# A change to a kernel

A Trainium2 kernel in Tile. Each change is traced through the code before it is run; then its result is given, and at the end why.

## The inputs

From the reference program:

~~~python
D_MODEL = 1024
BATCH = 1
SEQ = 1024
DEPTH = 1
GRID_W = 64
CTX_LEN = 256
N_MIXERS = 2
RMS_EPS = 1e-6
S5_GROUP = 16
S5_GROUPS = D_MODEL // S5_GROUP
S5_STATE = 64
S5_DT_MIN = 1e-3
S5_DT_MAX = 1e-1
SSD_EXPAND = 2
SSD_D_INNER = SSD_EXPAND * D_MODEL
SSD_HEAD_DIM = 64
SSD_HEADS = SSD_D_INNER // SSD_HEAD_DIM
SSD_GROUPS = 8
SSD_STATE = 128
SSD_CONV = 5
SSD_CHUNK = 128
SSD_CONV_CH = SSD_D_INNER + 2 * SSD_GROUPS * SSD_STATE
SSD_PROJ = SSD_D_INNER + SSD_CONV_CH + 2 * SSD_HEADS
SSD_DT_MIN = 1e-3
SSD_DT_MAX = 1e-1
N_EXPERTS = 16
N_EXPERT_GROUPS = 4
EXPERTS_PER_GROUP = N_EXPERTS // N_EXPERT_GROUPS
TOP_K = 2
D_EXPERT = 512
F32 = jnp.float32
kernel_name = 'hybrid_s5_ssd_moe_prefix_dit'
~~~

The reference program's inputs, by name, type and shape:

~~~text
x: float32 [1, 1024, 1024]
c: float32 [1, 1024]
ctx: float32 [1, 256, 1024]
c_ctx: float32 [1024]
mod_w: float32 [1, 1024, 6144]
mod_b: float32 [1, 6144]
norm1_g: float32 [1, 1024]
norm2_g: float32 [1, 1024]
final_g: float32 [1024]
s5_lam_re: float32 [1, 2, 64, 64]
s5_lam_im: float32 [1, 2, 64, 64]
s5_log_dt: float32 [1, 2, 64]
s5_b_re: float32 [1, 64, 64, 16]
s5_b_im: float32 [1, 64, 64, 16]
s5_c_re: float32 [1, 64, 16, 64]
s5_c_im: float32 [1, 64, 16, 64]
s5_d: float32 [1, 1024]
s5_glu_w: float32 [1, 1024, 2048]
s5_glu_b: float32 [1, 2048]
ssd_in_w: float32 [0, 1024, 6208]
ssd_conv_w: float32 [0, 5, 4096]
ssd_conv_b: float32 [0, 4096]
ssd_dt_bias: float32 [0, 2, 32]
ssd_a_log: float32 [0, 2, 32]
ssd_d: float32 [0, 32]
ssd_norm_g: float32 [0, 2048]
ssd_out_w: float32 [0, 2048, 1024]
router_w: float32 [1024, 16]
router_b: float32 [16]
moe_w1: float32 [1, 16, 1024, 512]
moe_w3: float32 [1, 16, 1024, 512]
moe_w2: float32 [1, 16, 512, 1024]
~~~

## The kernel

This version passes the check below. Parts that the changes do not touch are left out, as marked.

~~~python
import math
from contextlib import ExitStack
import concourse.bass as bass
import concourse.tile as tile
from concourse import mybir
from concourse._compat import with_exitstack
F32 = mybir.dt.float32
F16 = mybir.dt.float16
I32 = mybir.dt.int32
AF = mybir.ActivationFunctionType
ALU = mybir.AluOpType
PSUM = bass.MemoryType.PSUM
DRAM = bass.MemoryType.DRAM
P = 128
D = 1024
NG = 64
T = 8
NB = 8
NBATCH = NG // NB
CH = 128
CC = 32
CS = CC + CH
NE = 16
FE = 512
MAGIC = 12582912.0
TWO_PI = 2.0 * math.pi
WS = 64.0
ORDER = ("C X H Ra MB MO SX T1 GT E LX Y W",
         "U Rb C X H TG T0 K GTR Y MM",
         "GLO C X H Rc MB MO SX T1 GT E LX Y W",
         "U C X H TG T0 K Y MM")
F0 = 4
FB = (2, 3, 3)
EPS = 1e-6
def _split(v, bits):
    m, e = math.frexp(v)
    s = 2.0 ** bits
    return math.ldexp(round(m * s) / s, e)
@with_exitstack
def hybrid_kernel(ctx, tc, x, xu, ctxs, cc, mod_w, mod_b, mbn, n2g, fg, lam_re, lam_im, log_dt,
                  b_ri, c_ri, d_rep, glu_w, glu_b, router_w, router_b, w1, w3, w2, out):
    nc = tc.nc
    V, S, G, PE = nc.vector, nc.scalar, nc.gpsimd, nc.tensor
    def tt(o, a, b, op, eng=None):
        (eng or V).tensor_tensor(out=o, in0=a, in1=b, op=op)
    def ts(o, a, s1, s2, op0, op1=None, eng=None):
        if op1 is None:
            (eng or V).tensor_scalar(o, a, s1, None, op0=op0)
        else:
            (eng or V).tensor_scalar(o, a, s1, s2, op0=op0, op1=op1)
    def stt(o, a, s, b, op0, op1):
        V.scalar_tensor_tensor(out=o, in0=a, scalar=s, in1=b, op0=op0, op1=op1)
    def rsqrt(pool, o, v, n, w, nm):
        it = pool.tile([P, w], I32, tag="rsi", name=f"rsi{nm}")
        a = pool.tile([P, w], F32, tag="rsa", name=f"rsa{nm}")
        ts(it[:n], v.bitcast(I32), 1, None, ALU.arith_shift_right)
        ts(it[:n], it[:n], -1.0, 1597463007.0, ALU.mult, ALU.add)
        y = it[:n].bitcast(F32)
        for i in range(3):
            tt(a[:n], y, y, ALU.mult)
            stt(a[:n], a[:n], -0.5, v, ALU.mult, ALU.mult)
            d = o if i == 2 else y
            stt(d, a[:n], 1.5, y, ALU.add, ALU.mult)
    def bc(ap, dims):
        return bass.AP(tensor=ap.tensor, offset=ap.offset, ap=[list(ap.ap[0])] + dims)
    ctx.enter_context(tc.manual_schedule())
    dr = ctx.enter_context(tc.tile_pool(name="dr", bufs=1, space=DRAM))
    cp = ctx.enter_context(tc.tile_pool(name="cp", bufs=1))
    rawp = ctx.enter_context(tc.tile_pool(name="rawp", bufs=1))
    rawt = [rawp.tile([P, 2048], F32, name=f"raw{i}") for i in range(4)]
    nld = [0]
    def ld(name):
        nld[0] += 1
        return rawt[(nld[0] - 1) % 4]
    ident = cp.tile([P, P], F32, name="ident")
    ii = cp.tile([P, P], I32, name="ii")
    G.iota(ii, pattern=[[1, P]], base=0, channel_multiplier=-1)
    ts(ident, ii, 0.0, None, ALU.is_equal)
    tri = cp.tile([P, P], F16, name="tri")
    ts(tri, ii, 0.0, None, ALU.is_gt)
    ones = cp.tile([P, P], F16, name="ones")
    V.memset(ones, 1.0)
    lst = cp.tile([P, P], I32, name="lst")
    dst = cp.tile([P, P], I32, name="dst")
    nei = cp.tile([P, NE], I32, name="nei")
    nki = cp.tile([P, NE], I32, name="nki")
    jsel = [cp.tile([P, P], F32, name=f"jsel{i}") for i in range(2)]
    modd = dr.tile([2, 6 * D], F32, name="modd")
    TW = D + 2
    tokd = dr.tile([D, TW], F32, name="tokd")
    x1d = dr.tile([D + P, D], F32, name="x1d")
    gstack = ExitStack()
    gtp = gstack.enter_context(tc.tile_pool(name="gtp", bufs=1))
    gT = [gtp.tile([P, NBATCH, 2, 4, CH], F16, name=f"gT{i}") for i in range(2)]
    with ExitStack() as sx:
        mp = sx.enter_context(tc.tile_pool(name="mp", bufs=1))
        px = sx.enter_context(tc.tile_pool(name="px", bufs=2, space=PSUM))
        pm_ = sx.enter_context(tc.tile_pool(name="pm", bufs=1, space=PSUM))
        pz = sx.enter_context(tc.tile_pool(name="pz", bufs=2, space=PSUM))
        pyy = sx.enter_context(tc.tile_pool(name="pyy", bufs=1, space=PSUM))
        def mbank(name):
            return pz.tile([P, 512], F32, tag="m", name=name)
        bb = mp.tile([P, NG, 2, 16], F32, name="bb")
        cr = mp.tile([P, NG, 2, 16], F32, name="cr")
        wg = [mp.tile([P, T, NG], F32, name=f"wg{i}") for i in range(3)]
        wy = [mp.tile([P, T, NG], F32, name=f"wy{i}") for i in range(2)]
        m8 = mp.tile([P, NG], F32, name="m8")
        f8 = mp.tile([P, NG], F32, name="f8")
        gs = mp.tile([P, 4, NG], F32, name="gs")
        rr = mp.tile([P, CS], F32, name="rr")
        dk = mp.tile([P, 16, 16], F32, name="dk")
        ij = mp.tile([P, CS], F32, name="ij")
        hpi = mp.tile([P, 1], F32, name="hpi")
        sc = mp.tile([P, 8, 32], F32, name="sc")
        G.memset(sc[:, :, 2:], 0.0)
        bpads = [mp.tile([P, 4, 2, 32], F32, name=f"bpad{i}") for i in range(3)]
        NX = 2 + D // P
        def mod_load(part, kb):
            wt = ld(f"mw{part}_{kb}")
            nc.sync.dma_start(wt, mod_w[kb * P:(kb + 1) * P, part * 2048:(part + 1) * 2048])
            return wt
        def mod_mm(part, kb, wt, pm):
            for j in range(4):
                PE.matmul(pm[32 * j:32 * j + 32, :], sc[:, kb, :], wt[:, j * 512:(j + 1) * 512],
                          start=(kb == 0), stop=(kb == 7), tile_position=(0, 32 * j))
        def mod_bias(part):
            bt = rawp.tile([P, 512], F32, tag="mb", bufs=1, name=f"mb{part}")
            st["mb", part] = bt
            for j in range(4):
                nc.sync.dma_start(bt[32 * j:32 * j + 32, :],
                                  bass.AP(tensor=mod_b.tensor, offset=mod_b.offset + part * 2048 + j * 512, ap=[[0, 32], [1, 512]]))
        def mod_out(part, pm):
            bt = st.pop(("mb", part))
            tt(bt, pm, bt, ALU.add)
            for j in range(4):
                o0 = part * 2048 + j * 512
                nc.sync.dma_start(modd[0:1, o0:o0 + 512], bt[32 * j:32 * j + 1, :])
        with tc.tile_pool(name="dp", bufs=1) as dp:
            cnt = [0]
            def tmp(n=NG):
                cnt[0] += 1
                return dp.tile([P, n], F32, name=f"dt{cnt[0]}")
            lr, li, ldt = tmp(), tmp(), tmp()
            ccs = dp.tile([P, 8, 2], F32, name="ccs")
            dre = dp.tile([P, 16], F32, name="dre")
            em = dp.tile([P, 16], F32, name="em")
            mbt = mp.tile([P, 24], F32, name="mbt")
# ... lines 148 to 153 left out
            br = dp.tile([P, NG, 2, 16], F32, name="br")
# ... lines 155 to 160 left out
            xst = [dp.tile([P, 2, D], F32, name="xst")]
# ... lines 162 to 169 left out
            pm0 = pm_.tile([P, 512], F32, tag="pm", name="pm0")
            for kb in range(4):
                mod_mm(0, kb, cw[kb], pm0)
                cw.append(mod_load(0, kb + 4))
            G.iota(ij, pattern=[[1, CS]], base=0, channel_multiplier=0, allow_small_or_imprecise_dtypes=True)
            pi_ = dp.tile([P, 1], I32, name="pi_")
            G.iota(pi_, pattern=[[1, 1]], base=0, channel_multiplier=1)
            for bp in bpads:
                G.memset(bp, 0.0)
            def pcolf(op, v):
                a = dp.tile([P, 1], I32, name=f"pi{op}{v}")
                b = mp.tile([P, 1], F32, name=f"pf{op}{v}")
                ts(a, pi_, v, None, op)
                V.tensor_copy(b, a)
                return b
            mc, mg = mp.tile([P, 16], F32, name="mc"), mp.tile([P, 8], F32, name="mg")
            p7, p15 = pcolf(ALU.bitwise_and, 7), pcolf(ALU.bitwise_and, 15)
# ... lines 187 to 191 left out
            def vexp(o, y, n):
                k, r, p, yc = tmp(n), tmp(n), tmp(n), tmp(n)
                ki = dp.tile([P, n], I32, name=f"ki{cnt[0]}")
# ... lines 195 to 210 left out
            vexp(me, ee, 2 * NG)
            V.tensor_copy(m8, me[:, NG:])
            mag = me[:, :NG]
            th, k, r = tmp(), tmp(), tmp()
# ... lines 215 to 236 left out
            pw = [dp.tile([P, 9, NG], F32, name=f"pw{i}") for i in range(2)]
# ... lines 238 to 248 left out
            v1, v2 = tmp(4 * NG), tmp(4 * NG)
            def power(lo, n):
                m = lo - 1
                w = n * NG
                xr, xi = pw[0][:, 1:1 + n], pw[1][:, 1:1 + n]
# ... lines 254 to 258 left out
                tt(a2, xi, bi_, ALU.mult)
                tt(pw[0][:, lo:lo + n], a1, a2, ALU.subtract)
                tt(a1, xr, bi_, ALU.mult)
                tt(a2, xi, br_, ALU.mult)
                tt(pw[1][:, lo:lo + n], a1, a2, ALU.add)
            tt(t1, lr, lr, ALU.mult)
            tt(t2, li, li, ALU.mult)
# ... lines 266 to 276 left out
            def b16(a):
                return bc(a, [[1, NG], [0, 16]])
            power(2, 1)
            power(3, 2)
            power(5, 4)
            F, B_ = slice(0, 64), slice(64, 128)
            for i in range(2):
                sg = -1.0 if i else 1.0
                S.activation(wg[i][F], pw[i][F, 7::-1], AF.Copy)
                S.activation(wg[i][B_], pw[i][B_, 0:8], AF.Copy)
# ... lines 287 to 289 left out
            u1 = dp.tile([P, NG, 16], F32, name="u1")
            u2 = dp.tile([P, NG, 16], F32, name="u2")
# ... lines 292 to 297 left out
            acc = mp.tile([P, NX], F32, name="acc")
            def stat(q):
                for i in range(2):
                    S.activation(xst[q][:, i], xst[q][:, i], AF.Square, accum_out=acc[:, 2 * q + i:2 * q + i + 1])
# ... lines 302 to 306 left out
        wk = sx.enter_context(tc.tile_pool(name="wk", bufs=1))
        NQ = NG // 4
        st = {}
        def load_x(Q):
            xq = wk.tile([P, 4, CS], F32, tag="xq", bufs=2, name=f"xq{Q}")
            nc.sync.dma_start(xq, xu[Q].rearrange("p (g c) -> p g c", g=4))
            st["x", Q] = xq
        def b1(a, ri, g0):
            return bc(a[:, g0, ri], [[32, 4], [0, T], [1, 16]])
        def wb(a, g0):
            return bc(a[:, 0, g0:g0 + 1], [[1, 4], [NG, T], [0, 16]])
        def tab_g(Q, eng):
            pr = [wk.tile([P, 4, T * 16], F32, tag=f"G{i}", name=f"G{Q}_{i}") for i in range(4)]
            for i, (ri, w) in enumerate(((0, 0), (1, 2), (0, 1), (1, 0))):
                tt(pr[i].rearrange("p g (s k) -> p g s k", k=16), b1(bb, ri, 4 * Q), wb(wg[w], 4 * Q), ALU.mult, eng)
            st["pr", Q] = pr
        def tab_y(Q, ri, eng):
            if ri == 0:
                st["Y", Q] = wk.tile([P, 4, 2, 10, 16], F32, tag="Y", bufs=4, name=f"Y{Q}")
            ye = st["Y", Q]
            ya = wk.tile([P, 4, T, 16], F32, tag="ya", name=f"ya{Q}_{ri}")
            tt(ya, b1(cr, 0, 4 * Q), wb(wy[ri], 4 * Q), ALU.mult, eng)
            tt(ye[:, :, ri, 1:9], b1(cr, 1, 4 * Q), wb(wy[1 - ri], 4 * Q), ALU.mult, eng)
            tt(ye[:, :, ri, 1:9], ya, ye[:, :, ri, 1:9], ALU.subtract if ri else ALU.add, eng)
        def edges(Q):
            ye, bp = st["Y", Q], bpads[Q % 3]
            for ri in range(2):
                S.activation(ye[:, :, ri, 0::9], bc(cr[:, 4 * Q, ri], [[32, 4], [0, 2], [1, 16]]), AF.Copy, scale=-1.0 if ri else 1.0)
            for d in range(2):
                hs = slice(64 * d, 64 * d + 64)
                S.activation(bp[hs, :, :, 16 * d:16 * d + 16], bb[hs, 4 * Q:4 * Q + 4], AF.Copy)
        def prep_gt(Q):
            pr = st.pop(("pr", Q))
            gt = wk.tile([P, 4, 2, P], F32, tag="GT", bufs=2, name=f"GT{Q}")
            for ri in range(2):
                pb = mbank(f"pgt{Q}_{ri}")
                for i in range(4):
                    for a in range(2):
                        PE.matmul(pb[:, i * P:(i + 1) * P], pr[2 * ri + a][:, i], ident, is_transpose=True,
                                  start=(a == 0), stop=(a == 1))
                S.activation(gt[:, :, ri], pb.rearrange("p (g m) -> p g m", g=4), AF.Copy)
            st["GT", Q] = gt
        def mtiles(Q):
            st["M", Q] = wk.tile([P, 4, P], F32, tag="M", bufs=3, name=f"M{Q}")
        def prep_k(Q):
            ye, bp = st["Y", Q], bpads[Q % 3]
            ks = wk.tile([P, 160], F32, tag="ks", name=f"ks{Q}")
# ... lines 354 to 364 left out
            Kd = dr.tile([4, 2, 16, 160], F32, name=f"Kd{Q}")
            Ld = dr.tile([16, 4, 15, 16], F32, name=f"Ld{Q}")
            Md = dr.tile([T, 64, P], F32, name=f"Md{Q}")
# ... lines 368 to 370 left out
            nc.sync.dma_start(Md.rearrange("s q m -> q s m"),
                              bass.AP(tensor=Ld.tensor, offset=Ld.offset + 7 * 16, ap=[[240, 64], [-16, T], [1, P]]))
            if ("M", Q) not in st:
                mtiles(Q)
            nc.sync.dma_start(st["M", Q], Md.rearrange("s (k g) m -> (s k) g m", g=4))
        def rot_t(b):
            sn = wk.tile([P, 8, 2, CS], F32, tag="sn", bufs=2, name=f"sn{b}")
            co = wk.tile([P, 8, CS], F32, tag="co", bufs=2, name=f"co{b}")
            st["rot", b] = sn, co
        def rot_a(b):
            if ("rot", b) not in st:
                rot_t(b)
            sn, co = st["rot", b]
            for g in range(8):
                S.activation(sn[:, g, 0], ij, AF.Identity, scale=f8[:, 8 * b + g:8 * b + g + 1])
        def rot_b(b):
            sn, co = st["rot", b]
            return [lambda: ts(co, sn[:, :, 0], MAGIC, None, ALU.add),
                    lambda: stt(sn[:, :, 0], co, -MAGIC, sn[:, :, 0], ALU.add, ALU.subtract)]
        def rot_c(b):
            sn, co = st["rot", b]
            S.activation(co, sn[:, :, 0], AF.Abs)
            S.activation(sn[:, :, 1], sn[:, :, 0], AF.Sin, scale=TWO_PI)
            S.activation(sn[:, :, 0], sn[:, :, 0], AF.Sin, scale=-TWO_PI)
            S.activation(co, co, AF.Sin, scale=-TWO_PI, bias=hpi)
        RS = {0: rot_a, 2: rot_b, 3: rot_c}
        def scale_x(Q):
            xq = st["x", Q]
            tt(xq, xq, bc(rr, [[0, 4], [1, CS]]), ALU.mult, G)
        def prep_u(Q):
            g0 = 4 * Q
            xq = st.pop(("x", Q))
            u = wk.tile([P, 4, CC + CS], F32, tag="U", bufs=3, name=f"U{Q}")
            for i in range(4):
                S.activation(u[:, i, CC:CS], xq[:, i, CC:], AF.Identity,
                             scale=gs[:, 1, g0 + i:g0 + i + 1], bias=gs[:, 0, g0 + i:g0 + i + 1])
            uc = wk.tile([P, 4, CC], F32, tag="uc", name=f"uc{Q}")
            st["U", Q] = u
            def ctx_scale():
                tt(uc, xq[:, :, 0:CC], bc(gs[:, 3, g0:g0 + 1], [[1, 4], [0, CC]]), ALU.mult)
            def ctx_shift():
                tt(bc(u, [[CC + CS, 4], [CS, 2], [1, CC]]), bc(uc, [[CC, 4], [0, 2], [1, CC]]),
                   bc(gs[:, 2, g0:g0 + 1], [[1, 4], [0, 2], [0, CC]]), ALU.add)
            return [ctx_scale, ctx_shift]
        def x_mm(n):
            Q, h = divmod(n, 2)
            gt, u = st["GT", Q], st["U", Q]
            xb = px.tile([P, 2, 512], F32, tag="x", name=f"xb{n}")
            for i in range(2):
                gl = 2 * h + i
                for ri in range(2):
                    o = xb[:, i, ri * CS:(ri + 1) * CS]
                    PE.matmul(o[0:64], gt[:, gl, ri, 0:64], u[:, gl, 0:CS], start=True, stop=True, tile_position=(0, 0))
                    PE.matmul(o[64:128], gt[:, gl, ri, 64:128], u[:, gl, CS + CC - 1:CC - 1:-1],
                              start=True, stop=True, tile_position=(0, 64))
            st["X", n] = xb[:, :, :2 * CS].rearrange("p i (r c) -> p i r c", r=2)
        def chain(n, fills):
            lo = CC - 1
            a = n + 1 if n + 1 < 2 * NQ else None
            z = n if n >= 0 else None
            def tabs(m):
                sn, co = st["rot", m // 4]
                return sn, co, 2 * (m % 4)
            def scan(k):
                if a is not None:
                    ri, i = divmod(k, 2)
                    V.tensor_tensor_scan(xa[:, i, ri], bc(m8[:, 2 * a + i:2 * a + i + 1], [[0, CS]]), xa[:, i, ri], 0.0,
                                         op0=ALU.mult, op1=ALU.add)
            if a is not None:
                xa = st["X", a]
                sna, coa, ga = tabs(a)
                r2 = wk.tile([P, 2, 2, CS], F32, tag="r2", name=f"r2_{a}")
                tt(r2, xa[:, :, ::-1], sna[:, ga:ga + 2], ALU.mult)
                tt(xa, xa, bc(coa[:, ga], [[CS, 2], [0, 2], [1, CS]]), ALU.mult)
            if z is not None:
                sv = st.pop(("X", z))[:, :, :, lo:lo + CH]
                snz, coz, gz = tabs(z)
                hq = wk.tile([P, 2, 2, CH], F32, tag="hq", bufs=2, name=f"hq{z}")
                q2 = wk.tile([P, 2, 2, CH], F32, tag="q2", name=f"q2_{z}")
                tt(q2, sv[:, :, ::-1], snz[:, gz:gz + 2, ::-1, lo:lo + CH], ALU.mult)
            if a is not None:
                tt(xa, xa, r2, ALU.add)
            if z is not None:
                tt(hq, sv, bc(coz[:, gz, lo:], [[CS, 2], [0, 2], [1, CH]]), ALU.mult)
            scan(0)
            if z is not None:
                tt(hq, hq, q2, ALU.add)
                st["hq", z] = hq
            scan(1)
            if fills:
                fills.pop(0)()
            scan(2)
            if fills:
                fills.pop(0)()
            scan(3)
            while fills:
                fills.pop(0)()
        def hcopy(n):
            hq = st.pop(("hq", n))
            hf = wk.tile([P, 2, 2, CH], F32, tag="hf", bufs=1, name=f"hf{n}")
            S.activation(hf[0:64], hq[0:64], AF.Copy)
            S.activation(hf[64:128], hq[64:128, :, :, ::-1], AF.Copy)
            st["hf", n] = hf
        def y_mm(n):
            Q, h = divmod(n, 2)
            b, gb = Q // 2, 4 * (Q % 2) + 2 * h
            hf, u, ye, mt_ = st.pop(("hf", n)), st["U", Q], st["Y", Q], st["M", Q]
            yb = pyy.tile([P, 512], F32, tag="y", name=f"y{n}")
            for i in range(2):
                yo = yb[:, i * P:(i + 1) * P]
                PE.matmul(yo, u[:, 2 * h + i, CC:CS], mt_[:, 2 * h + i], start=True, stop=False)
                for ri in range(2):
                    PE.matmul(yo, hf[:, i, ri], ye[:, 2 * h + i, ri, 1:9].rearrange("p t k -> p (t k)"),
                              start=False, stop=(ri == 1))
            if n % 4 == 0:
                st["gx"] = wk.tile([P, T, P], F32, tag="gx", name=f"gx{b}")
            gx = st["gx"]
            S.activation(gx[:, :, gb * 16:(gb + 2) * 16].rearrange("p t (g k) -> p g t k", k=16),
                         yb[:, :256].rearrange("p (g t k) -> p g t k", g=2, t=T), AF.Gelu_apprx_tanh)
        def g_tr(b):
            gx = st["gx"]
            for q in range(2):
                pb = mbank(f"pgx{b}_{q}")
                for i in range(4):
                    PE.transpose(pb[:, i * P:(i + 1) * P], gx[:, 4 * q + i], ident)
                pv = pb.rearrange("p (t c) -> p t c", t=4)
                S.activation(gT[q][:, b, 0], pv, AF.Copy)
                st["pgx", b, q] = pv
        def g_lo(b):
            return [lambda q=q: tt(gT[q][:, b, 1], st.pop(("pgx", b, q)), gT[q][:, b, 0], ALU.subtract) for q in range(2)]
        for Q in range(2):
            load_x(Q)
        mtiles(0)
        ee_ = wk.tile([P, 2, 8, 16], F32, tag="gx", name="ee_")
# ... lines 505 to 528 left out
        rn = mp.tile([P, NX], F32, name="rn")
        rsqrt(mp, rn, acc, P, NX, "x")
        rm = wk.tile([P, NX, 16], F32, tag="uc", name="rm")
        tt(rm, bc(rn, [[1, NX], [0, 16]]), bc(mc, [[0, NX], [1, 16]]), ALU.mult)
        pr_ = mbank("prr")
        PE.matmul(pr_[:, :CS], es_.rearrange("p s k -> p (s k)"), rm.rearrange("p j c -> p (j c)"), start=True, stop=True)
        V.tensor_copy(rr, pr_[:, :CS])
        rot_c(0)
        scale_x(0)
        mod_mm(0, 7, cw[7], pm0)
        m0 = rawp.tile([P, 512], F32, tag="mb", bufs=1, name="m0")
# ... lines 540 to 543 left out
        gv = mp.tile([P, 2, 2, 8], F32, name="gv")
# ... lines 545 to 547 left out
        gm_ = wk.tile([P, 32, 8], F32, tag="ya", name="gm_")
        tt(gm_, bc(gv, [[1, 32], [0, 8]]), bc(mg, [[0, 32], [1, 8]]), ALU.mult)
        pg = mbank("pg")
        PE.matmul(pg[:, :4 * NG], ek.rearrange("p s k -> p (s k)"), gm_.rearrange("p v g -> p (v g)"), start=True, stop=True)
        V.tensor_copy(gs.rearrange("p v g -> p (v g)"), pg[:, :4 * NG])
        for f in prep_u(0):
            f()
        x_mm(0)
        scale_x(1)
        load_x(2)
        wts_ = [mod_load(1, i) for i in range(2)]
        edges(1)
        prep_gt(1)
        prep_k(1)
        fills = []
        def task(k, n):
            h, Q = n % 2, n // 2
            b = n // 4 + 1
            if k == "C" and n < 2 * NQ:
                chain(n, fills)
            elif k == "X" and n < 2 * NQ - 2:
                x_mm(n + 2)
            elif k == "H" and 0 < n <= 2 * NQ:
                hcopy(n - 1)
            elif k == "Y" and 0 < n <= 2 * NQ:
                y_mm(n - 1)
            elif k in ("Ra", "Rb", "Rc") and n >= 0 and b < NBATCH:
                fills.extend({"Ra": rot_a, "Rb": rot_b, "Rc": rot_c}[k](b) or [])
            elif k == "MB" and Q in (3, 7):
                mod_bias(1 + Q // 4)
            elif k == "MO" and Q in (4, 8):
                mod_out(Q // 4, pmx[0])
            elif k == "SX" and 1 < Q + 2 < NQ:
                scale_x(Q + 2)
            elif k == "TG" and Q + 3 < NQ:
                tab_g(Q + 3, G)
            elif k == "T0" and Q + 3 < NQ:
                tab_y(Q + 3, 0, G)
            elif k == "T1" and Q + 2 < NQ:
                tab_y(Q + 2, 1, G)
            elif k == "K" and n > 0 and Q + 2 < NQ:
                prep_k(Q + 2)
            elif k == "GT" and Q + 2 < NQ:
                prep_gt(Q + 2)
            elif k == "E" and Q + 2 < NQ:
                edges(Q + 2)
            elif k == "U" and Q + 2 < NQ:
                fills.extend(prep_u(Q + 2))
            elif k == "LX" and Q + 3 < NQ:
                load_x(Q + 3)
            elif k == "GTR" and n >= 5:
                g_tr(n // 4 - 1)
            elif k == "GLO" and n >= 6:
                fills.extend(g_lo((n - 1) // 4 - 1))
            elif k == "W" and 0 <= Q + 1 < 8 and h == 0:
                if Q < 8 and Q % 4 == 0:
                    pmx[0] = pm_.tile([P, 512], F32, tag="pm", name=f"pm{1 + Q // 4}")
                if Q < 7:
                    wts_.extend(mod_load(1 + (Q + 1) // 4, 2 * ((Q + 1) % 4) + i) for i in range(2))
            elif k == "MM" and 0 <= Q < 8:
                for i in range(2):
                    mod_mm(1 + Q // 4, 2 * (Q % 4) + i, wts_.pop(0), pmx[0])
        pmx = [None]
        for n in range(-1, 2 * NQ + 2):
            for k in ORDER[n % 4].split():
                task(k, n)
        for f in g_lo(NQ // 2 - 1):
            f()
    pieces = [(nm, hf) for nm in ("w1", "w3", "w2") for hf in range(2)]
    srcs = {"w1": (w1, 8), "w3": (w3, 8), "w2": (w2, 4)}
    def load_raw(e, i, eng=None):
        nm, hf = pieces[i]
        src, kb = srcs[nm]
        k2 = kb // 2
        (eng or nc.sync).dma_start(rawt[i].rearrange("p (k f) -> p k f", k=k2),
                          src[e, hf * k2 * P:(hf + 1) * k2 * P].rearrange("(k p) f -> p k f", p=P))
# ... lines 624 to 626 left out
    def w8(a, k):
        return a.rearrange("p (k f) -> p k f", k=k)
    W = [{}, {}]
    for nm, t_ in (("w1", gT[0]), ("w3", gT[1])):
        fl = t_.rearrange("p b h t c -> p (b h t c)")
        W[0][nm] = [w8(fl[:, i * 4096:(i + 1) * 4096], 8) for i in range(2)]
    def split(e, i, q, pool=False):
        nm, hf = pieces[i]
        o = hf * 2048 + q * 1024
        hi, lo = [a.rearrange("p k f -> p (k f)")[:, o:o + 1024] for a in W[e % 2][nm]]
        rw_ = rawt[i][:, q * 1024:(q + 1) * 1024]
        S.activation(hi, rw_, AF.Copy, scale=WS)
        if pool:
            ts(rw_, rw_, WS, None, ALU.mult, eng=G)
            tt(lo, rw_, hi, ALU.subtract, G)
        else:
            stt(lo, rw_, WS, hi, ALU.mult, ALU.subtract)
    with ExitStack() as sx:
        gwp = sx.enter_context(tc.tile_pool(name="gwp", bufs=1))
        gp = sx.enter_context(tc.tile_pool(name="gp", bufs=1))
        gl2 = sx.enter_context(tc.tile_pool(name="gl2", bufs=2))
        pzz = sx.enter_context(tc.tile_pool(name="pzz", bufs=2, space=PSUM))
        pmm = sx.enter_context(tc.tile_pool(name="pmm", bufs=3, space=PSUM))
        pac = sx.enter_context(tc.tile_pool(name="pac", bufs=1, space=PSUM))
        def mbank(name):
            return pmm.tile([P, 512], F32, tag="m", name=name)
        raws = {}
        def glu_load(h, j):
            raws[h, j] = ld(f"graw{h}_{j}")
            nc.sync.dma_start(raws[h, j].rearrange("p (k f) -> p k f", k=2), glu_w[h, 2 * j:2 * j + 2].rearrange("k p f -> p k f"))
        for j in range(4):
            glu_load(0, j)
        def brow(name, src, off, n=D, pool=None, tag=None):
            t_ = (pool or gp).tile([P, n], F32, name=name, **({"tag": tag} if tag else {}))
            nc.sync.dma_start(t_, bass.AP(tensor=src.tensor, offset=src.offset + off, ap=[[0, P], [1, n]]))
            return t_
        hold = {}
        def load_xr(t):
            xr = gl2.tile([P, D], F32, tag="xr", name=f"xr{t}")
            nc.sync.dma_start(xr, xv_[t])
            hold["x", t] = xr
        gw = [[gwp.tile([P, 8, 2, 512], F16, name=f"gw{h}_{i}") for i in range(2)] for h in range(2)]
        def glu_split(h, kb):
            r_ = raws[h, kb // 2].rearrange("p (k i f) -> p k i f", k=2, i=2)[:, kb % 2]
            hi, lo = gw[h][0][:, kb], gw[h][1][:, kb]
            S.activation(hi, r_, AF.Copy, scale=WS)
            stt(lo, r_, WS, hi, ALU.mult, ALU.subtract)
        g1r = brow("g1r", modd, 2 * D)
        gbr = brow("gbr", glu_b, 0, 2 * D)
        load_xr(0)
        rt = sx.enter_context(tc.tile_pool(name="rt", bufs=1))
        nt = [0]
        def rtile(shape, dt=F32):
            nt[0] += 1
            return rt.tile([P] + shape, dt, name=f"rt{nt[0]}")
        def red(o, a, op):
            V.tensor_reduce(out=o, in_=a, axis=mybir.AxisListType.X, op=op)
# ... lines 684 to 710 left out
        pls = pac.tile([P, 512], F32, tag="acc", name="plst")
        def route_a(a, b):
            w = b - a
            r = slice(a, b)
            def v(t_, dims):
                return bc(t_[:, a], dims)
            tt(sel[:, r].rearrange("p t g e -> p t (g e)"), sall[:, r], bc(rbr, [[0, w], [1, NE]]), ALU.add)
            tt(pr[:, r, :, 0:3], sel[:, r, :, 0:3], sel[:, r, :, 1:4], ALU.add)
# ... lines 719 to 755 left out
        def route_b(a, b):
            w, r = b - a, slice(a, b)
            pp = mbank(f"ppos{a}")
            ppv = pp[:, :w * NE]
            hold["pos", a] = ppv
            PE.matmul(ppv, tri, mk[:, r].rearrange("p t g e -> p (t g e)"), start=True, stop=False)
            PE.matmul(ppv, ones, cm[:, r].rearrange("p t e -> p (t e)"), start=False, stop=True)
        def route_c(a, b):
            w, r, ppv = b - a, slice(a, b), hold.pop(("pos", a))
            def v(t_, dims):
                return bc(t_[:, a], dims)
            tt(pos[:, r], ppv.rearrange("p (t g e) -> p t g e", t=w, g=4), bc(ebase, [[0, w], [4, 4], [1, 4]]), ALU.add)
            tt(pt4[:, r], v(pos, [[16, w], [1, 4], [4, 4]]), v(goh, [[4, w], [0, 4], [1, 4]]), ALU.mult)
# ... lines 769 to 777 left out
            for t in range(a, b):
                for j in range(2):
                    oh = [rt.tile([P, P], F16, tag=f"oh{i}", bufs=12, name=f"oh{t}_{j}_{i}") for i in range(2)]
# ... lines 781 to 783 left out
        def route_d(a, b):
            for t in range(a, b):
                for j in range(2):
                    oh = hold.pop(("oh", t, j))
                    PE.matmul(pls[:, :P], oh[0], oh[1], start=(t == 0 and j == 0), stop=(t == T - 1 and j == 1))
        def z_mm(t, hs, hooks={}, k0=0, k1=8):
            if k0 == 0:
                for h in hs:
                    hold["z", t, h] = pzz.tile([P, 2, 512], F32, tag="z", name=f"z{t}_{h}")
            gt = gT[t // 4]
            for kb in range(k0, k1):
                if kb in hooks:
                    hooks[kb]()
                for h in hs:
                    zz = hold["z", t, h]
                    for a, w in ((0, 0), (0, 1), (1, 0)):
                        for i in range(2):
                            PE.matmul(zz[:, i], gt[:, kb, a, t % 4], gw[h][w][:, kb, i],
                                      start=(kb == 0 and a == 0 and w == 0), stop=(kb == 7 and a == 1))
        def z_post(t, h):
            zz = hold.pop(("z", t, h))
            hs = slice(h * 512, h * 512 + 512)
            y = gl2.tile([P, 512], F32, tag="y", name=f"y{t}_{h}")
            sg = gl2.tile([P, 512], F32, tag="sg", name=f"sg{t}_{h}")
# ... lines 808 to 814 left out
            if h == 0:
                hold["s", t] = gl2.tile([P, 4], F32, tag="s1", name=f"s1_{t}")
            S.activation(y, xr[:, hs], AF.Square, accum_out=hold["s", t][:, h:h + 1])
        def norm2(t):
            xr, s1 = hold["x", t], hold.pop(("s", t))
            nc.sync.dma_start(x1v[t], xr)
            tt(s1[:, 2:3], s1[:, 0:1], s1[:, 1:2], ALU.add)
            ts(s1[:, 2:3], s1[:, 2:3], 1.0 / D, EPS, ALU.mult, ALU.add)
            rsqrt(gl2, s1[:, 3:4], s1[:, 2:3], P, 1, f"n{t}")
            hold["r", t] = s1[:, 3:4]
        def tokens(t, eng=V):
            xr, s2 = hold["x", t], hold["r", t]
            hn = gl2.tile([P, D], F32, tag="hn", name=f"hn{t}")
            if eng is V:
                stt(hn, xr, s2, sc2r, ALU.mult, ALU.mult)
            else:
                ts(hn, xr, s2, None, ALU.mult, eng=eng)
                tt(hn, hn, sc2r, ALU.mult, eng)
            tt(hn, hn, sh2r, ALU.add, eng)
            hl = gl2.tile([P, 2, D], F16, tag="hl", bufs=1, name=f"hl{t}")
# ... lines 835 to 837 left out
        def xtr(t):
            xr = hold["x", t]
            hT = gl2.tile([P, 8, P], F32, tag="hT", bufs=1, name=f"hT{t}")
            for q in range(2):
                pb = mbank(f"phn{t}_{q}")
                for i in range(4):
                    kb = 4 * q + i
                    PE.transpose(pb[:, i * P:(i + 1) * P], xr[:, kb * P:(kb + 1) * P], ident)
                S.activation(hT[:, 4 * q:4 * q + 4], pb.rearrange("p (k c) -> p k c", k=4), AF.Copy)
            hold["hT", t] = hT
        def logits(t):
            hT = hold.pop(("hT", t))
            pl = mbank(f"pl{t}")
            for kb in range(8):
                PE.matmul(pl[:, :NE], hT[:, kb], rw[:, kb], start=(kb == 0), stop=(kb == 7))
            lt = gl2.tile([P, NE], F32, tag="lt", name=f"lt{t}")
            stt(lt, pl[:, :NE], hold["r", t], hold["cb"], ALU.mult, ALU.add)
            S.activation(sall[:, t], lt, AF.Sigmoid)
        def rc_a():
            stt(sc2r, sc2r, 1.0, n2r, ALU.add, ALU.mult)
            onef = gp.tile([1, P], F32, name="onef")
            hold["onef"] = onef
            V.memset(onef, 1.0)
            pv_ = mbank("psv")
            for i, r_ in enumerate((sc2r, sh2r)):
                for kb in range(8):
                    PE.matmul(pv_[:, 8 * i + kb:8 * i + kb + 1], r_[0:1, kb * P:(kb + 1) * P], onef[:, 0:1], start=(i == 0 and kb == 0), stop=(i == 1 and kb == 7))
            svT = gp.tile([P, 2, 8], F32, name="svT")
            hold["svT"] = svT
            V.tensor_copy(svT.rearrange("p i k -> p (i k)"), pv_[:, :16])
        def rc_b():
            pc_ = mbank("pcr")
            for kb in range(8):
                PE.matmul(pc_[:1, :NE], hold["svT"][:, 1, kb:kb + 1], rw[:, kb], start=(kb == 0), stop=(kb == 7))
            hold["c1"] = gp.tile([1, NE], F32, name="c1")
            V.tensor_copy(hold["c1"], pc_[:1, :NE])
            tt(rw, rw, bc(hold["svT"], [[1, 8], [0, NE]]), ALU.mult)
        def rc_c():
            pc2 = mbank("pcr2")
            PE.matmul(pc2[:, :NE], hold["onef"], hold["c1"], start=True, stop=True)
            hold["cb"] = gp.tile([P, NE], F32, name="cb")
            V.tensor_copy(hold["cb"], pc2[:, :NE])
# ... lines 880 to 891 left out
        rbr = gp.tile([P, NE], F32, name="rbr")
        nc.sync.dma_start(rbr, bass.AP(tensor=router_b.tensor, offset=router_b.offset, ap=[[0, P], [1, NE]]))
        rw = gp.tile([P, 8, NE], F32, name="rw")
        nc.sync.dma_start(rw, router_w)
        zr = gl2.tile([P, D], F32, tag="hn", name="zr")
# ... lines 897 to 911 left out
        for t in range(2, T):
# ... lines 913 to 923 left out
            if t == 7:
                tokens(t - 1, G)
                z_mm(t, z1, {2: lambda: logits(t - 1), 6: lambda: route_d(0, 6)}, 2, 8)
            else:
                z_mm(t, z1, {2: lambda: logits(t - 1)})
            hold.pop(("x", t - 1))
            if t == 2:
                for i in range(4):
# ... lines 932 to 934 left out
            if t == 6:
                route_a(0, 6)
            elif t < T - 1:
                tokens(t)
            if t in (4, 5):
# ... lines 940 to 969 left out
    with ExitStack() as sx:
        wts = sx.enter_context(tc.tile_pool(name="wts", bufs=1))
        raw2 = sx.enter_context(tc.tile_pool(name="raw2", bufs=1))
        ec = sx.enter_context(tc.tile_pool(name="ec", bufs=1))
        es = sx.enter_context(tc.tile_pool(name="es", bufs=1))
        ew = sx.enter_context(tc.tile_pool(name="ew", bufs=2))
        psz = sx.enter_context(tc.tile_pool(name="psz", bufs=3, space=PSUM))
        pst = sx.enter_context(tc.tile_pool(name="pst", bufs=3, space=PSUM))
        psy = sx.enter_context(tc.tile_pool(name="psy", bufs=1, space=PSUM))
        identh = ec.tile([P, P], F16, name="identh")
        V.tensor_copy(identh, ident)
        g2r = ec.tile([P, D], F32, name="g2r")
        nc.sync.dma_start(g2r, bass.AP(tensor=modd.tensor, offset=modd.offset + 5 * D, ap=[[0, P], [1, D]]))
        ts(g2r, g2r, 1.0 / WS, None, ALU.mult)
        for i in range(2):
            rawt.append(raw2.tile([P, 2048], F32, name=f"raw{4 + i}"))
        W[0]["w2"] = [wts.tile([P, 4, D], F16, name=f"w2{i}_0") for i in range(2)]
        for nm in ("w1", "w3", "w2"):
            W[1][nm] = [wts.tile([P, srcs[nm][1], 4096 // srcs[nm][1]], F16, name=f"{nm}{i}_1") for i in range(2)]
        TK = [es.tile([P, TW], F32, name=f"tk0_{s}") for s in range(3)]
        TT_ = [[es.tile([P, 8, P], F16, name=f"tT{i}_{s}") for i in range(2)] for s in range(2)]
        PY = [psy.tile([P, 512], F32, name=f"py{h}") for h in range(2)]
        for h in range(2):
            V.memset(PY[h], 0.0)
        PG = [es.tile([P, 1], F32, name=f"pg{i}") for i in range(2)]
        PD = [es.tile([P, 1], I32, name=f"pd{i}") for i in range(2)]
        YT = [es.tile([P, D], F32, name=f"yt{i}") for i in range(2)]
        HW_ = [es.tile([P, 4, P], F16, name=f"hw{i}") for i in range(2)]
        for i in range(2):
            G.memset(HW_[i], 0.0)
        pad = es.tile([P, 1], I32, name="pad")
        G.iota(pad, pattern=[[1, 1]], base=D, channel_multiplier=1)
        SPL = ((0, 0), (0, 1), (1, 0))
        def gather(tk, col):
            G.indirect_dma_start(out=tk, out_offset=None, in_=tokd, in_offset=bass.IndirectOffsetOnAxis(ap=col, axis=0))
        def tr(tk, tT, tag, half=(0, 1)):
            th = tk[:, :D].bitcast(F16)
            for i in half:
                pb = pst.tile([P, 8, P], F16, tag="t", name=f"pt{tag}_{i}")
                for kb in range(8):
                    PE.transpose(pb[:, kb], th[:, i * D + kb * P:i * D + (kb + 1) * P], identh)
                S.activation(tT[i], pb, AF.Copy)
        def ts_tile(e, tT, tag, fill, mid):
            w = W[e % 2]
            z1 = psz.tile([P, 512], F32, tag="z", name=f"z1{tag}")
            for kb in range(8):
                for n, (a, b) in enumerate(SPL):
                    PE.matmul(z1, tT[a][:, kb], w["w1"][b][:, kb], start=(kb == 0 and n == 0), stop=(kb == 7 and n == 2))
            fill(F0 if e == 0 else 6)
            sl_ = ew.tile([P, 512], F32, tag="sl", name=f"sl{tag}")
            S.activation(sl_, z1, AF.Silu, scale=1.0 / WS)
            hh = [ew.tile([P, 4, P], F16, tag=f"hh{i}", name=f"hh{i}_{tag}") for i in range(2)]
            h32 = ew.tile([P, 512], F32, tag="h32", name=f"h32{tag}")
            for q in range(2):
                qs = slice(256 * q, 256 * q + 256)
                z3 = psz.tile([P, 512], F32, tag="z", name=f"z3{tag}_{q}")
                for kb in range(8):
                    for n, (a, b) in enumerate(SPL):
                        PE.matmul(z3[:, :256], tT[a][:, kb], w["w3"][b][:, kb, qs], start=(kb == 0 and n == 0), stop=(kb == 7 and n == 2))
                fill(1)
                stt(h32[:, qs], z3[:, :256], 1.0 / WS, sl_[:, qs], ALU.mult, ALU.mult)
            for q in range(2):
                pb = pst.tile([P, 512], F32, tag="t", name=f"ph{tag}_{q}")
# ... lines 1033 to 1038 left out
                mid(q)
            return hh
        def ws_tile(e, tT, tag, fill, mid):
            N = 64
            w = W[e % 2]
            hh = HW_
            for fb in range(4):
                pb = psz.tile([P, 512], F32, tag="z", name=f"zw{tag}_{fb}")
                for i, nm in enumerate(("w1", "w3")):
                    for kb in range(8):
                        for n, (a, b) in enumerate(SPL):
                            PE.matmul(pb[:, i * P:i * P + N], w[nm][a][:, kb, fb * P:(fb + 1) * P], tT[b][:, kb, :N],
                                      start=(kb == 0 and n == 0), stop=(kb == 7 and n == 2))
                fill(2)
                sl_ = ew.tile([P, 512], F32, tag="sl", name=f"sl{tag}_{fb}")
                S.activation(sl_[:, :N], pb[:, :N], AF.Silu, scale=1.0 / WS)
                h32 = ew.tile([P, 512], F32, tag="h32", name=f"h32{tag}_{fb}")
# ... lines 1056 to 1059 left out
            mid(1)
            return hh
        def s2(e, hh, half):
            w = W[e % 2]["w2"]
            for fb in range(4):
                for a, b in SPL:
                    for h in range(2):
                        PE.matmul(PY[h], hh[a][:, fb], w[b][:, fb, h * 512:(h + 1) * 512],
                                  start=(fb == 0 and a == 0 and b == 0), stop=(fb == 3 and a == 1))
                if fb == 1:
                    half()
        nyt = [0]
        def evac(gate, dcol):
            nyt[0] += 1
            yt = YT[nyt[0] % 2]
            for h in range(2):
                hs = slice(h * 512, (h + 1) * 512)
                stt(yt[:, hs], PY[h], gate, g2r[:, hs], ALU.mult, ALU.mult)
            G.indirect_dma_start(out=x1d, out_offset=bass.IndirectOffsetOnAxis(ap=dcol, axis=0), in_=yt, in_offset=None,
                                 compute_op=ALU.add)
        def gsel(o, tk, jc, tag):
            g = ew.tile([P, 1], F32, tag="g", name=f"g{tag}")
            tt(g, tk[:, D:D + 1], jc[0], ALU.mult)
            stt(o, tk[:, D + 1:D + 2], jc[1], g, ALU.mult, ALU.add)
        def jcols(c):
            return [jsel[i][:, c:c + 1] for i in range(2)]
        def arm(e, k):
            pend = [(i, q) for i in range(6) for q in range(2)] if e + 1 < NE else []
            def fill(n):
                for _ in range(min(n, len(pend))):
                    i, q = pend.pop(0)
                    split(e + 1, i, q)
                    if q == 1 and e + 2 < NE:
                        load_raw(e + 2, i)
            def nxt(q):
                if e + 1 < NE:
                    tr(TK[(e + 1) % 3], TT_[(e + 1) % 2], f"{e}k{k}", (q,))
# ... lines 1097 to 1099 left out
            if k == 0:
# ... lines 1101 to 1104 left out
                nxt(1)
                return
            tk, tT, tkn = TK[e % 3], TT_[e % 2], None
            def more(j):
                tk_ = ew.tile([P, TW], F32, tag="tk1", bufs=1, name=f"tk{j}_{e}k{k}")
                gather(tk_, lst[:, 8 * e + j:8 * e + j + 1])
                return tk_
            if len(tiles) > 1:
                tkn = more(1)
            for j, kind in enumerate(tiles):
# ... lines 1115 to 1117 left out
                gate = PG[e % 2] if last else ew.tile([P, 1], F32, tag="gt", name=f"gt{tag}")
                gsel(gate, tk, jcols(8 * e + j), tag)
                if last:
                    V.tensor_copy(PD[e % 2], dcol)
                hh = (ws_tile if kind == "w" else ts_tile)(e, tT, tag, fill, nxt if last else lambda q: None)
                if not last:
                    tTn = [ew.tile([P, 8, P], F16, tag=f"tU{i}", bufs=1, name=f"tU{i}{tag}") for i in range(2)]
                s2(e, hh, (lambda: None) if last else lambda: tr(tkn, tTn, tag + "t"))
                if not last:
                    fill(3)
                    evac(gate, dcol)
                if not last:
                    tk, tT = tkn, tTn
                    if j + 2 < len(tiles):
                        tkn = more(j + 2)
            fill(12)
            if k == 7:
# ... lines 1135 to 1137 left out
                with tc.For_i(3 * P, nes[e], P) as r0:
                    tg = f"{e}k{k}n"
                    cidx = ew.tile([P, 1], I32, tag="cidx", name=f"cidx{e}")
                    V.tensor_copy(cidx, lst[:, bass.ds(r0 // P + e * 8, 1)])
                    didx = ew.tile([P, 1], I32, tag="didx", name=f"didx{e}")
                    V.tensor_copy(didx, dst[:, bass.ds(r0 // P + e * 8, 1)])
                    jc = [ew.tile([P, 1], F32, tag=f"jc{i}", name=f"jc{i}_{e}") for i in range(2)]
                    for i in range(2):
                        V.tensor_copy(jc[i], jsel[i][:, bass.ds(r0 // P + e * 8, 1)])
                    tk2 = ew.tile([P, TW], F32, tag="tk1", bufs=1, name=f"tk2_{e}")
                    gather(tk2, cidx)
                    gate = ew.tile([P, 1], F32, tag="gt", name=f"gt{tg}")
                    gsel(gate, tk2, jc, tg)
                    tT2 = [ew.tile([P, 8, P], F16, tag=f"tU{i}", bufs=1, name=f"tV{i}{e}") for i in range(2)]
# ... lines 1152 to 1168 left out
        _, rvs = nc.values_load_multi_w_load_instructions(nki[0:1, 0:NE], min_val=0, max_val=7)
        _, nes = nc.values_load_multi_w_load_instructions(nei[0:1, 0:NE], min_val=0, max_val=D)
# ... lines 1171 to 1177 left out
    with tc.tile_pool(name="fin", bufs=2) as fp, tc.tile_pool(name="finc", bufs=1) as fc:
        fgr = fc.tile([P, D], F32, name="fgr")
# ... lines 1180 to 1182 left out
        for t in range(T):
            x1s.append(fp.tile([P, D], F32, tag="x1", bufs=T, name=f"x1_{t}"))
            (nc.sync if t % 2 else nc.scalar).dma_start(x1s[t], x1v[t])
        t0 = 0
        for n in FB:
            s1_ = fp.tile([P, n], F32, tag=f"s1{n}", name=f"fs{t0}")
            s2_ = fp.tile([P, n], F32, tag=f"s2{n}", name=f"f2{t0}")
            for i in range(n):
                jk = fp.tile([P, D], F32, tag="jk", name=f"jk{t0}_{i}")
# ... lines 1192 to 1199 left out
def layout(inputs):
    import numpy as np
    a = {k: np.asarray(v) for k, v in inputs.items()}
    def ri(re, im, pat):
        return np.ascontiguousarray(np.stack([re.transpose(pat), im.transpose(pat)], axis=2))
    r = {}
    r['x'] = a['x'].reshape(CH, T * D)
    r['xu'] = np.concatenate([a[k].reshape(n, T, 16, 4, 16).transpose(2, 1, 4, 3, 0) for k, n in (('ctx', CC), ('x', CH))],
                             axis=-1).reshape(16, P, 4 * CS)
    r['ctxs'] = a['ctx'].reshape(CC, T * D)
    r['cc'] = np.stack([a['c'].reshape(8, P).T, a['c_ctx'].reshape(8, P).T], axis=2)
# ... lines 1211 to 1228 left out
    r['w2'] = a['moe_w2'][0]
    return {k: np.ascontiguousarray(v) for k, v in r.items()}
def kernel(**inputs):
    import numpy as _np
# ... lines 1233 to 1238 left out
    for name, a in layout(inputs).items():
        arrays[f"in_{name}_dram"] = a
        args.append(nc.dram_tensor(f"in_{name}_dram", a.shape, _mybir.dt.from_np(a.dtype), kind="ExternalInput").ap())
    args.append(nc.dram_tensor("out_0_dram", (D, D), F32, kind="ExternalOutput").ap())
    with _tile.TileContext(nc) as tc:
        hybrid_kernel(tc, *args)
    r = _run(nc, [arrays], core_ids=[0])
    return _np.asarray(r.results[0]["out_0_dram"]).reshape(1, D, D)
~~~

## The check

Each version is built for the chip and then run in the instruction-level simulator with its race detector on. The run must end, and the outputs must be finite and agree with the reference within bounds. A version can fail by a data race, a semaphore race, a deadlock, NaN or inf, wrong values, a read of memory that it has not written, or a refusal by the build. The simulator fills memory that was never written with NaN and refuses most reads of bytes that still belong to an earlier tile. Tile gives a tile its slot at its first write; tiles of one tag take their slots in the order in which the code first writes them, while other ready work may be reordered; a deadlock over slots is found when the kernel is built.

## Change 1, to the kernel above

~~~diff
--- before.py
+++ after.py
@@ -25,10 +25,7 @@
 MAGIC = 12582912.0
 TWO_PI = 2.0 * math.pi
 WS = 64.0
-ORDER = ("C X H Ra MB MO SX T1 GT E LX Y W",
-         "U Rb C X H TG T0 K GTR Y MM",
-         "GLO C X H Rc MB MO SX T1 GT E LX Y W",
-         "U C X H TG T0 K Y MM")
+ORDER = ('C X Ra MB MO SX T1 GT E LX Y W H', 'U Rb C X TG T0 K GTR Y MM H', 'GLO C X Rc MB MO SX T1 GT E LX Y W H', 'U C X TG T0 K Y MM H')
 F0 = 4
 FB = (2, 3, 3)
 EPS = 1e-6
@@ -94,7 +91,7 @@
     gT = [gtp.tile([P, NBATCH, 2, 4, CH], F16, name=f"gT{i}") for i in range(2)]
     with ExitStack() as sx:
         mp = sx.enter_context(tc.tile_pool(name="mp", bufs=1))
-        px = sx.enter_context(tc.tile_pool(name="px", bufs=2, space=PSUM))
+        px = sx.enter_context(tc.tile_pool(name="px", bufs=4, space=PSUM))
         pm_ = sx.enter_context(tc.tile_pool(name="pm", bufs=1, space=PSUM))
         pz = sx.enter_context(tc.tile_pool(name="pz", bufs=2, space=PSUM))
         pyy = sx.enter_context(tc.tile_pool(name="pyy", bufs=1, space=PSUM))
@@ -415,54 +412,47 @@
         def x_mm(n):
             Q, h = divmod(n, 2)
             gt, u = st["GT", Q], st["U", Q]
-            xb = px.tile([P, 2, 512], F32, tag="x", name=f"xb{n}")
+            xb = [px.tile([P, 512], F32, tag="x", name=f"xb{n}_{i}") for i in range(2)]
             for i in range(2):
                 gl = 2 * h + i
                 for ri in range(2):
-                    o = xb[:, i, ri * CS:(ri + 1) * CS]
+                    o = xb[i][:, ri * CS:(ri + 1) * CS]
                     PE.matmul(o[0:64], gt[:, gl, ri, 0:64], u[:, gl, 0:CS], start=True, stop=True, tile_position=(0, 0))
                     PE.matmul(o[64:128], gt[:, gl, ri, 64:128], u[:, gl, CS + CC - 1:CC - 1:-1],
                               start=True, stop=True, tile_position=(0, 64))
-            st["X", n] = xb[:, :, :2 * CS].rearrange("p i (r c) -> p i r c", r=2)
-        def chain(n, fills):
+            st["X", n] = [b_[:, :2 * CS].rearrange("p (r c) -> p r c", r=2) for b_ in xb]
+        def tabs(m, i):
+            sn, co = st["rot", m // 4]
+            return sn[:, 2 * (m % 4) + i], co[:, 2 * (m % 4) + i]
+        def chain(z, fills):
+            a = z + 1
             lo = CC - 1
-            a = n + 1 if n + 1 < 2 * NQ else None
-            z = n if n >= 0 else None
-            def tabs(m):
-                sn, co = st["rot", m // 4]
-                return sn, co, 2 * (m % 4)
-            def scan(k):
-                if a is not None:
-                    ri, i = divmod(k, 2)
-                    V.tensor_tensor_scan(xa[:, i, ri], bc(m8[:, 2 * a + i:2 * a + i + 1], [[0, CS]]), xa[:, i, ri], 0.0,
-                                         op0=ALU.mult, op1=ALU.add)
-            if a is not None:
-                xa = st["X", a]
-                sna, coa, ga = tabs(a)
-                r2 = wk.tile([P, 2, 2, CS], F32, tag="r2", name=f"r2_{a}")
-                tt(r2, xa[:, :, ::-1], sna[:, ga:ga + 2], ALU.mult)
-                tt(xa, xa, bc(coa[:, ga], [[CS, 2], [0, 2], [1, CS]]), ALU.mult)
-            if z is not None:
-                sv = st.pop(("X", z))[:, :, :, lo:lo + CH]
-                snz, coz, gz = tabs(z)
+            hi_ = range(2)
+            if z >= 0:
                 hq = wk.tile([P, 2, 2, CH], F32, tag="hq", bufs=2, name=f"hq{z}")
                 q2 = wk.tile([P, 2, 2, CH], F32, tag="q2", name=f"q2_{z}")
-                tt(q2, sv[:, :, ::-1], snz[:, gz:gz + 2, ::-1, lo:lo + CH], ALU.mult)
-            if a is not None:
-                tt(xa, xa, r2, ALU.add)
-            if z is not None:
-                tt(hq, sv, bc(coz[:, gz, lo:], [[CS, 2], [0, 2], [1, CH]]), ALU.mult)
-            scan(0)
-            if z is not None:
+                sv = [x_[:, :, lo:lo + CH] for x_ in st.pop(("X", z))]
+                for i in hi_:
+                    tt(q2[:, i], sv[i][:, ::-1], tabs(z, i)[0][:, ::-1, lo:lo + CH], ALU.mult)
+                for i in hi_:
+                    tt(hq[:, i], sv[i], bc(tabs(z, i)[1][:, lo:], [[0, 2], [1, CH]]), ALU.mult)
+            if a < 2 * NQ:
+                xa = st["X", a]
+                r2 = wk.tile([P, 2, 2, CS], F32, tag="r2", name=f"r2_{a}")
+                tt(r2[:, 0], xa[0][:, ::-1], tabs(a, 0)[0], ALU.mult)
+            if z >= 0:
                 tt(hq, hq, q2, ALU.add)
                 st["hq", z] = hq
-            scan(1)
-            if fills:
-                fills.pop(0)()
-            scan(2)
-            if fills:
-                fills.pop(0)()
-            scan(3)
+            if a < 2 * NQ:
+                tt(r2[:, 1], xa[1][:, ::-1], tabs(a, 1)[0], ALU.mult)
+                for i in hi_:
+                    tt(xa[i], xa[i], bc(tabs(a, i)[1], [[0, 2], [1, CS]]), ALU.mult)
+                for i in hi_:
+                    tt(xa[i], xa[i], r2[:, i], ALU.add)
+                for ri in range(2):
+                    for i in hi_:
+                        V.tensor_tensor_scan(xa[i][:, ri], bc(m8[:, 2 * a + i:2 * a + i + 1], [[0, CS]]), xa[i][:, ri], 0.0,
+                                             op0=ALU.mult, op1=ALU.add)
             while fills:
                 fills.pop(0)()
         def hcopy(n):
@@ -567,8 +557,8 @@
                 chain(n, fills)
             elif k == "X" and n < 2 * NQ - 2:
                 x_mm(n + 2)
-            elif k == "H" and 0 < n <= 2 * NQ:
-                hcopy(n - 1)
+            elif k == "H" and 0 <= n < 2 * NQ:
+                hcopy(n)
             elif k == "Y" and 0 < n <= 2 * NQ:
                 y_mm(n - 1)
             elif k in ("Ra", "Rb", "Rc") and n >= 0 and b < NBATCH:
~~~

### Trace

1. The hunks, in order.
 - `ORDER`: `H` leaves its place after `X` and goes to the end of all four strings. The other letters keep their relative order.
 - `px`: `bufs=2` becomes `bufs=4`, PSUM tag `x`.
 - `x_mm`: one `[P, 2, 512]` tile becomes two `[P, 512]` tiles, and `st["X", n]` becomes a list of two APs of shape `[P, 2, CS]`.
 - `tabs` moves out of `chain` and returns the planes of one group, touching `sn` and `co`.
 - `chain`: bank-spanning operations are cut per `i`, the z part goes first, and fills run after all scans. Tags: `hq`, `q2`, `r2`.
 - `task`: `hcopy(n)` runs for `0 <= n < 2*NQ` instead of `hcopy(n - 1)`. Tag: `hf`, `bufs=1`.

2. PSUM space. Before: `px` 2 x 4096 B = 4 banks. After: 4 x 2048 B = 4 banks. With `pm` 1, `pz` 2 and `pyy` 1 the sum is 8 banks, exactly what exists. The matmul output `o` is 160 fp32 columns; for `ri=1` it covers columns 160..319, inside 512. Space and bank bounds hold.

3. Do the accumulation bits survive the split? Each x matmul is a lone group with `start=True, stop=True`. The second one (`ri=1`) clears bits of the whole bank in its quadrants, but the Trainium skill's PSUM page says that only bits are cleared, not data, and no later matmul accumulates on those columns. Formerly `xb[:, i]` was likewise one bank per `i`. Halves `o[0:64]` and `o[64:128]` land in column tiles 0 and 64, matching the tile positions. Nothing is lost.

4. Slots of tag `x`, with first writes in code order.
 - Before the loop: `x_mm(0)` takes slots 0, 1.
 - n=-1: `chain(-1)` has z=-1, a=0 and works in slots 0, 1; then `x_mm(1)` takes 2, 3.
 - n=0: `chain(0)` pops X(0), reads it into `q2` and `hq`, and scans X(1); then `x_mm(2)` needs slots 0, 1, whose last readers are those DVE reads, earlier in the program.
 - n=15: `chain(15)` reads X(15), `x_mm(17)` reuses its banks.
 - n=29: `x_mm(31)`, the last by `n < 2 * NQ - 2` = 30.
 - n=31: z=31, a=32, so the a part is skipped.
 Could a slot be requested while its holder is freed only later? `C` precedes `X` in all four strings, so the release always comes first. No cycle here.

5. Shapes of the z part. `sv[i] = x_[:, :, 31:159]` is `[P, 2, 128]`; 31+128=159 is at most 160. `tabs(z, i)[0]` is `sn[:, 2*(z%4)+i]`, `[P, 2, CS]`, index at most 7. `[:, ::-1, lo:lo + CH]` reverses ri, as the old `::-1` on axis 2 did. `q2[:, i]` is `[P, 2, 128]`. The cosine is `bc(co_plane[:, 31:], [[0, 2], [1, 128]])`: same start as the old pattern at group `gz+i`, whose `[CS, 2]` dim stepped one group. The products equal the old ones, and both planes of `hq` and `q2` are written before `tt(hq, hq, q2, ALU.add)`.

6. Shapes of the a part. `r2[:, 0]` and `r2[:, 1]` both receive the swapped X times sine before X is overwritten: the two r2 writes precede the `for i in hi_` multiply by cosine. Then the add, then the scans in order (ri,i) = (0,0),(0,1),(1,0),(1,1), using `m8` column `2*a+i`; the old `divmod(k, 2)` gave the same pairs. At a=0 the columns are 0, 1; at a=31, 62, 63. Does reading the swapped value come too late anywhere? No: both reads are finished in dependency order, and Tile tracks the write after read.

7. Operand legality. Every DVE operation with an X operand has that one PSUM input; `sn`, `co`, `r2` and the `m8` broadcast are in SBUF. Outputs into PSUM are fp32. All start at partition 0, so two SBUF inputs share a quadrant. The patterns of the operations cut per `i` have fewer dims than before.

8. Which rotation tables are live? `chain(3)` has z=3 with rot 0 and a=4 with rot 1. Ra at n=0 fills rot 1's `sn`; Rb at n=1 queues two fills; Rc at n=2 computes the sines after `chain(2)`. With fills now run after all scans of `chain(1)`, are they still ahead of Rc? The `while fills` loop empties the list within `chain(1)`, so yes. Rot 2 at n=4 reuses rot 0's slot, last read in `chain(3)`. At n=24 the last batch, b=7, starts; `b < NBATCH` stops n=28.

9. The other fills. `ctx_scale` and `ctx_shift` of `prep_u(Q+2)` are queued at odd n before `C`, drained in the same chain, and `x_mm` first needs that U at n+1 (n=1 queues U(2), `x_mm(4)` comes at n=2). `prep_u(1)` at n=-1 drains in `chain(-1)` before `x_mm(2)` at n=0. `g_lo` at n=6 has (5//4)-1 = 0, after `g_tr(0)` at n=5; it drains before that trip's `GT` asks for `m` banks. At n=30 it handles b=6; `g_tr(7)` at n=33 is followed by the loop over `g_lo(7)`. Is any fill queued after the last chain at n=31? n=31 has `U` with Q=15 and fails `Q + 2 < NQ`; n=32 has no GLO and n=33's Rb fails. Nothing is stranded.

10. `H` and `hf`. n=0: `chain(0)` writes hq0; `Y` is skipped; `hcopy(0)` stores hf0. n=1: `y_mm(0)` pops hf0 and st["hf", 0] exists; then `hcopy(1)` takes the single `hf` slot, whose readers were the matmuls of `y_mm(0)`, earlier in the program. n=17: Y of 16, then H of 17. n=31: Y of 30, H of 31. n=32: Y of 31, H excluded by `n < 2 * NQ`. `Y` precedes `H` in every string, so a read before the write or a slot cycle would need the opposite order, which occurs nowhere; of the two only the slot cycle could come of that order, since each `hf` is written a trip before `y_mm` reads it. hq has two slots and is copied in its own trip.

11. Side users of moved pieces. `gx`: at n=5 `GTR` precedes `Y`, so batch 0 is transposed before `y_mm(4)` takes a new `gx`; unchanged. `U`, `Y`, `M` and `GT` keep their order of allocation and use. `prep_k` is partly left out; its position among the letters is unchanged. Lines 505 to 528 are unseen, and no judgement is placed on them.

12. Weighing. No fault was found in space, order, indices or arithmetic. The riskiest new access is `y_mm(n-1)` reading `hf` with one slot after the copy moved a trip earlier; `Y` ahead of the final `H` in each string closes it, and for the X banks `C` ahead of `X` does. The sums are elementwise the same as before, so values should agree. The forecast is a pass.

Verdict before the run: it passes the check (chance of passing: 93 in 100).

### Result

The version passed the check.

## Why change 1 passed

A near version deadlocked:

~~~text
DeadlockException: Deadlock detected!
Tile hf5_1125 (needed by I-1126, InstActivation from kernel.py::464) is waiting for a slot of tag 'hf' of pool 'wk' (bufs=1); all of that tag's slots are held by hf4_1032.
Tile pgx0_1_1176 (needed by I-1177, InstMatmult from kernel.py::488) is waiting for a slot of tag 'm' of pool 'pz' (bufs=2); all of that tag's slots are held by pgx0_0_1170, pk4_1142.
Tile G6_0_1322 (needed by I-1326, InstTensorTensor from kernel.py::45) is waiting for a slot of tag 'G0' of pool 'wk' (bufs=1); all of that tag's slots are held by G5_0_1128.
If the tiles on a line above must be live at the same time, raise bufs= for their tag or give some of them another tag.
[cut]
~~~

From that version to this one:

~~~diff
--- before.py
+++ after.py
@@ -26,8 +26,5 @@
 TWO_PI = 2.0 * math.pi
 WS = 64.0
-ORDER = ("C X H Ra MB MO SX T1 GT E LX Y W",
-         "U Rb C X H TG T0 K GTR Y MM",
-         "GLO C X H Rc MB MO SX T1 GT E LX Y W",
-         "U C X H TG T0 K Y MM")
+ORDER = ('C X Ra MB MO SX T1 GT E LX Y W H', 'U Rb C X TG T0 K GTR Y MM H', 'GLO C X Rc MB MO SX T1 GT E LX Y W H', 'U C X TG T0 K Y MM H')
 F0 = 4
 FB = (2, 3, 3)
~~~

The riskiest spot is the single slot of `hf`. `hcopy(n)` now runs in trip n and asks for that slot while `y_mm(n - 1)` must still read the previous `hf`. Every new `ORDER` string puts `Y` before the final `H`, so the reader that frees the slot comes first.

The near version differs only in `ORDER`, with `H` directly after `X`. The message shows `hf5` waiting for the slot held by `hf4`. That is trip n=5, where `hcopy(5)` stands before `y_mm(4)`. Between them stand `K` and `GTR`: `pgx0_1` waits for an `m` bank, both held by `pgx0_0` and `pk4`. `pgx0_0` is read by a ScalarE copy queued behind the waiting `hcopy(5)` and again by `g_lo(0)` in trip 6, so the bank for `pgx0_1` must come from `pk4`. The evacuation of `pk4` is probably also a ScalarE copy behind `hcopy(5)`, but those lines of `prep_k` are left out. The matmuls of `y_mm(4)`, which would free `hf4`, come after the blocked transposes on TensorE.

Trip 5 is the first in which `g_tr` runs (`n >= 5`), which likely explains why earlier trips got through with the same inverted order. The wait of `G6_0` for `G5_0` fits a consequence: `prep_gt(5)`, the reader of `G5_0`, comes only in trip 6. The slot rule comes from the message and the stated check; the order comes from the code.

The trace in hindsight. The forecast was right. Step 10 decided it: "`Y` precedes `H` in every string, so a read before the write or a slot cycle would need the opposite order". The near version has that opposite order and deadlocks. Step 10 did not say which other tags would close the cycle; the message supplies `m`. Step 11 left lines 505 to 528 and part of `prep_k` unjudged, and the pass settles for the simulator that nothing there breaks. The PSUM split of steps 2 to 6 also passed there. A chip run was not run.

To carry over. When a copy into a tag with one slot moves a trip earlier, check in every order string that the previous tile's reader is issued before the new write, and look at which in-order engine work and shared banks lie between them.
